# A change to a kernel

A Trainium2 kernel in Tile. Each change is traced through the code before it is run; then its result is given, and at the end why.

## The inputs

From the reference program:

~~~python
D_MODEL = 2048
BATCH = 1
SEQ = 512
DEPTH = 1
CHUNK = 64
D_MIX = D_MODEL
D_HGRN = D_MIX // 2
HGRN_HEAD_DIM = 128
HGRN_HEADS = D_HGRN // HGRN_HEAD_DIM
D_SSM = D_MIX - D_HGRN
SSM_HEAD_DIM = 64
SSM_HEADS = D_SSM // SSM_HEAD_DIM
SSM_GROUPS = 4
SSM_HPG = SSM_HEADS // SSM_GROUPS
SSM_STATE = 128
SSM_CONV = 4
SSM_CONV_DIM = D_SSM + 2 * SSM_GROUPS * SSM_STATE
D_IN_PROJ = 4 * D_HGRN + D_SSM + SSM_CONV_DIM + SSM_HEADS
D_FF = 5632
FFN_CONV = 3
N_MOD = 6
EPS = 1e-6
DT_MIN = 1e-3
DT_MAX = 1e-1
A_MIN = 1.0
A_MAX = 16.0
kernel_name = 'hybrid_hgrn2_ssd_convffn_adaln'
_first_inputs = setup_inputs
_narrow_inputs = setup_inputs
~~~

The reference program's inputs, by name, type and shape:

~~~text
x: float32 [1, 512, 2048]
c: float32 [1, 2048]
w_mod: float32 [1, 2048, 12288]
b_mod: float32 [1, 12288]
norm1_w: float32 [1, 2048]
w_in: float32 [1, 2048, 7184]
hgrn_lb: float32 [2, 1024]
hgrn_gnorm_w: float32 [1, 1024]
ssd_conv_w: float32 [1, 4, 2048]
ssd_conv_b: float32 [1, 2048]
ssd_dt_bias: float32 [1, 16]
ssd_a_log: float32 [1, 16]
ssd_d: float32 [1, 16]
ssd_norm_w: float32 [1, 1024]
w_out: float32 [1, 2048, 2048]
norm2_w: float32 [1, 2048]
ffn_w_up: float32 [1, 2048, 11264]
ffn_conv_w: float32 [1, 3, 11264]
ffn_conv_b: float32 [1, 11264]
ffn_w_down: float32 [1, 5632, 2048]
final_norm_w: float32 [2048]
~~~

## The kernel

This version passes the check below. Parts that the changes do not touch are left out, as marked.

~~~python
from contextlib import ExitStack
import concourse.bass as bass
from concourse import mybir
from concourse._compat import with_exitstack
from concourse.masks import make_identity
F32 = mybir.dt.float32
F32R = mybir.dt.float32r
I8 = mybir.dt.int8
AF = mybir.ActivationFunctionType
ALU = mybir.AluOpType
PSUM = bass.MemoryType.PSUM
P = 128
S = 512
NT = S // P
D = 2048
KT = D // P
DH = 1024
HEADS = 8
GROUPS = 4
HPG = 4
HD = 64
DFF = 5632
NF = DFF // P
EPS = 1e-6
C_Q, C_F, C_V, C_G, C_Z, C_X, C_B, C_C, C_DT = 0, 1024, 2048, 3072, 4096, 5120, 6144, 6656, 7168
SEGMENTS = ((0, 0, 2), (1, 0, 2), (2, 0, 4), (1, 2, 6), (0, 2, 8), (2, 4, 10), (1, 6, 12), (0, 8, 16), (2, 10, 16),
            (1, 12, 16))
LEVELS = (1, 2, 4, 8, 16, 32, 64)
@with_exitstack
def hybrid_block_kernel(
    ctx: ExitStack,
    tc,
    x, c, w_mod, b_mod, norm1_w, w_in, hgrn_lb, hgrn_gnorm_w, ssd_conv_w, ssd_conv_b,
    ssd_dt_bias, ssd_a_log, ssd_d, ssd_norm_w, w_out, norm2_w, ffn_w_up, ffn_conv_w,
    ffn_conv_b, ffn_w_down, final_norm_w, out,
):
# ... lines 37 to 40 left out
    cst = ctx.enter_context(tc.tile_pool(name="cst", bufs=1))
    big = ctx.enter_context(tc.tile_pool(name="big", bufs=15))
    wst = ctx.enter_context(tc.tile_pool(name="wst", bufs=6))
    modp = ctx.enter_context(tc.tile_pool(name="modp", bufs=2))
    tmp = ctx.enter_context(tc.tile_pool(name="tmp", bufs=10))
    sml = ctx.enter_context(tc.tile_pool(name="sml", bufs=3))
    psa = ctx.enter_context(tc.tile_pool(name="psa", bufs=6, space=PSUM))
    psm = ctx.enter_context(tc.tile_pool(name="psm", bufs=2, space=PSUM))
    uid = [0]
    def nm(s):
        uid[0] += 1
        return f"{s}_{uid[0]}"
    def E(dtype=F32, name="e", tag="e"):
        return big.tile([P, 2048], dtype, tag=tag, name=nm(name), bufs={"e": 12, "y": 2, "a": 2}[tag])
    def T(name="t", dtype=F32):
        return tmp.tile([P, 512], dtype, tag="t", name=nm(name))
    def ACC(name="acc"):
        return psa.tile([P, 512], F32, tag="acc", name=nm(name))
    def MIS(name="mis"):
        return psm.tile([P, 512], F32, tag="mis", name=nm(name))
    def SM(cols, name="s"):
        return sml.tile([P, cols], F32, tag=f"s{cols}", name=nm(name))
    def CT(shape, name, dtype=F32):
        return cst.tile(shape, dtype, tag=name, name=name)
    V, A, G, PE = nc.vector, nc.scalar, nc.gpsimd, nc.tensor
    def bc(ap, shape):
        return ap.unsqueeze(len(ap.shape)).broadcast_to(shape)
    ident = CT([P, P], "ident")
    make_identity(nc, ident)
    ones = CT([P, P], "ones")
    V.memset(ones, 1.0)
    tri = CT([P, P], "tri")
    G.affine_select(out=tri, in_=ones, pattern=[[1, P]], base=0, channel_multiplier=-1,
                    compare_op=ALU.is_ge, fill=0.0)
    tri64 = CT([P, P], "tri64")
    V.tensor_copy(out=tri64, in_=tri)
    V.memset(tri64[0:64, 64:128], 0.0)
    suf = CT([P, P], "suf")
    G.affine_select(out=suf, in_=ones, pattern=[[-1, P]], base=-1, channel_multiplier=1,
                    compare_op=ALU.is_ge, fill=0.0)
    l1m = CT([P, P], "l1m")
    V.memset(l1m, 0.0)
    V.tensor_copy(out=l1m[0:64, 0:64], in_=suf[0:64, 0:64])
    V.tensor_scalar(out=l1m[64:128, 64:128], in0=tri[64:128, 64:128], scalar1=-1.0, scalar2=None, op0=ALU.mult)
    expo = CT([P, 32], "expo")
    V.memset(expo, -0.5)
    lmask = {}
    one8 = tmp.tile([P, 256], I8, tag="t", name="one8")
    V.memset(one8, 1)
    for h in LEVELS:
        nb = P // (2 * h)
        m = CT([P, 256], f"lm{h}", I8)
        G.affine_select(out=m, in_=one8, pattern=[[0, 4], [-2 * h, nb], [0, h]], base=0,
                        channel_multiplier=1, compare_op=ALU.is_ge, fill=0.0)
        G.affine_select(out=m, in_=m, pattern=[[0, 4], [2 * h, nb], [0, h]], base=h - 1,
                        channel_multiplier=-1, compare_op=ALU.is_ge, fill=0.0)
        lmask[h] = m
    def vec_t(parts, name, q=nc.gpsimd):
        rows = T(name + "r")
        n = sum(k for _, k in parts)
        r = 0
        for ap, k in parts:
            q.dma_start(out=rows[r:r + k, 0:P], in_=ap)
            r += k
        ps = MIS()
        PE.transpose(out=ps[:, 0:n], in_=rows[0:n, 0:P], identity=ident[0:n, 0:n])
        t = CT([P, n], name)
        V.tensor_copy(out=t, in_=ps[:, 0:n])
        return t
    def r1(ap):
        return ap.rearrange("o (r p) -> (o r) p", p=P)
    def r2(ap):
        return ap.rearrange("o w (r p) -> (o w r) p", p=P)
    cT = vec_t([(r1(c), KT)], "cT", nc.sync)
    csig = SM(KT)
    A.activation(out=csig, in_=cT, func=AF.Sigmoid)
    V.tensor_tensor(out=cT, in0=cT, in1=csig, op=ALU.mult)
    def wchunk(dram, k0, nk, pieces):
        raw = wst.tile([P, 2, 512], F32, tag="raw", name=nm("raw"))
        hi = wst.tile([P, 2, 512], F32R, tag="hi", name=nm("whi"), bufs=2)
        lo = wst.tile([P, 2, 512], F32R, tag="lo", name=nm("wlo"), bufs=2)
        o = w = 0
        parts = []
        for c0, n in pieces:
            nc.sync.dma_start(
                out=raw[:, 0:nk, o:o + n],
                in_=dram[k0 * P:(k0 + nk) * P, c0:c0 + n].rearrange("(k p) n -> p k n", p=P))
            if n < P:
                shp = [P, nk, P // n, n]
                parts.append((hi[:, 0:nk, o:o + P].rearrange("p k (r n) -> p k r n", n=n),
                              lo[:, 0:nk, o:o + P].rearrange("p k (r n) -> p k r n", n=n),
                              raw[:, 0:nk, o:o + n].unsqueeze(2).broadcast_to(shp)))
            else:
                w = o + n
            o += n
        if w:
            parts.insert(0, (hi[:, 0:nk, 0:w], lo[:, 0:nk, 0:w], raw[:, 0:nk, 0:w]))
        with tc.high_priority(offset=600):
            for h_, l_, r_ in parts:
                A.copy(out=h_, in_=r_)
                V.tensor_tensor(out=l_, in0=r_, in1=h_.bitcast(F32), op=ALU.subtract)
        return hi, lo
    def mm3(ps, lh, ll, rh, rl, first, last):
        PE.matmul(out=ps, lhsT=lh, rhs=rh, start=first, stop=False)
        PE.matmul(out=ps, lhsT=lh, rhs=rl, start=False, stop=False)
        PE.matmul(out=ps, lhsT=ll, rhs=rh, start=False, stop=last)
    modT = CT([P, 64], "modT")
    MCOL = {0: 0, 1: 16, 3: 32, 4: 48}
    def mod_unit(part, j2):
        u = part * 8 + j2
        acc = modp.tile([P, 512], F32, tag="macc", name=nm("macc"))[:, 0:256]
        for q in range(4):
            m = wst.tile([P, 4, 256], F32, tag="raw", name=nm("m"))
            nc.sync.dma_start(out=m, in_=wmod[q * 512:(q + 1) * 512, u * 256:(u + 1) * 256].rearrange(
                "(k p) n -> p k n", p=P))
            for k in range(4):
                kt = 4 * q + k
                if kt == 0:
                    V.tensor_scalar(out=acc, in0=m[:, k, :], scalar1=cT[:, kt:kt + 1], scalar2=None, op0=ALU.mult)
                else:
                    V.scalar_tensor_tensor(out=acc, in0=m[:, k, :], scalar=cT[:, kt:kt + 1], in1=acc,
                                           op0=ALU.mult, op1=ALU.add)
            if q < 3:
                yield
        ps = MIS()
        if part in (2, 5):
            PE.matmul(out=ps[:, 0:256], lhsT=ones, rhs=acc, start=True, stop=True)
            g = gates[part][:, j2 * 256:(j2 + 1) * 256]
            V.tensor_tensor(out=g, in0=g, in1=ps[:, 0:256], op=ALU.add)
        else:
            for i in range(2):
                PE.matmul(out=ps[:, i:i + 1], lhsT=acc[:, i * P:(i + 1) * P], rhs=ones[:, 0:1], start=True, stop=True)
            k = 2 * j2
            o = MCOL[part] + k
            V.tensor_tensor(out=modT[:, o:o + 2], in0=ps[:, 0:2], in1=bT[:, part * 16 + k:part * 16 + k + 2],
                            op=ALU.add)
            if part == 4:
                V.scalar_tensor_tensor(out=modT[:, o:o + 2], in0=modT[:, o:o + 2], scalar=1.0, in1=n2T[:, k:k + 2],
                                       op0=ALU.add, op1=ALU.mult)
        yield
    bg = []
    rate, credit = [0], [0]
    def tick(n=None):
        credit[0] += rate[0] if n is None else n
        while credit[0] >= 1:
            credit[0] -= 1
            while bg:
                if next(bg[0], "end") == "end":
                    bg.pop(0)
                else:
                    break
    def mod_pair(j2):
        acc = modp.tile([P, 512], F32, tag="macc", name=nm("macc"))
        for q in range(8):
            m = wst.tile([P, 2, 512], F32, tag="raw", name=nm("m"))
# ... lines 196 to 199 left out
            for k in range(2):
                kt = 2 * q + k
                if kt == 0:
                    V.tensor_scalar(out=acc, in0=m[:, k, :], scalar1=cT[:, kt:kt + 1], scalar2=None, op0=ALU.mult)
                else:
                    V.scalar_tensor_tensor(out=acc, in0=m[:, k, :], scalar=cT[:, kt:kt + 1], in1=acc,
                                           op0=ALU.mult, op1=ALU.add)
            yield
        with tc.high_priority(offset=3000):
            ps = MIS()
            for i in range(4):
                PE.matmul(out=ps[:, i:i + 1], lhsT=acc[:, i * P:(i + 1) * P], rhs=ones[:, 0:1], start=True, stop=True)
            k = 2 * j2
            V.tensor_tensor(out=modT[:, 16 + k:18 + k], in0=ps[:, 0:2], in1=bT[:, 16 + k:18 + k], op=ALU.add)
            V.scalar_tensor_tensor(out=modT[:, 16 + k:18 + k], in0=modT[:, 16 + k:18 + k], scalar=1.0,
                                   in1=n1T[:, k:k + 2], op0=ALU.add, op1=ALU.mult)
            V.tensor_tensor(out=modT[:, k:k + 2], in0=ps[:, 2:4], in1=bT[:, k:k + 2], op=ALU.add)
            make_h1(k)
            make_h1(k + 1)
    gates = {}
    def gate_tile(part):
        g = E(name="gate", tag="a")
        nc.scalar.dma_start(out=g, in_=b_mod[0, part * D:(part + 1) * D].partition_broadcast(P))
        gates[part] = g
    def mod_row(part, j2):
        acc = mod_acc(part * 8 + j2)
        ps = MIS()
        PE.matmul(out=ps[:, 0:256], lhsT=ones, rhs=acc, start=True, stop=True)
        g = gates[part][:, j2 * 256:(j2 + 1) * 256]
        V.tensor_tensor(out=g, in0=g, in1=ps[:, 0:256], op=ALU.add)
    def rstd_of(ssq, n, width):
        ms = SM(n, "ms")
        V.tensor_scalar(out=ms, in0=ssq, scalar1=1.0 / width, scalar2=EPS, op0=ALU.mult, op1=ALU.add)
        r = SM(n, "rstd")
        G.tensor_tensor(out=r, in0=ms, in1=expo[:, 0:n], op=ALU.pow)
        return r
    def rstd_bcast(rs):
        ps = MIS()
        for t in range(NT):
            PE.matmul(out=ps[:, t * P:(t + 1) * P], lhsT=rs[:, t:t + 1].broadcast_to([P, P]), rhs=ident,
                      start=True, stop=True)
        b = T("rstdb")
        A.copy(out=b, in_=ps)
        return b
    def transposed_one(src, dst, k0, t, evac, n=4):
        ps = MIS()
        for j in range(n):
            PE.transpose(out=ps[:, j * P:(j + 1) * P], in_=src[:, (k0 + j) * P:(k0 + j + 1) * P], identity=ident)
        o = dst.rearrange("p (j s) -> p j s", j=4)[:, k0 % 4:k0 % 4 + n, t * P:(t + 1) * P]
        i = ps[:, 0:n * P].rearrange("p (j s) -> p j s", j=n)
        if evac % 2:
            A.copy(out=o, in_=i)
        else:
            V.tensor_copy(out=o, in_=i)
    def modulate(src, kt, rb, a, sh, hi, lo):
        t = T("hm")
        V.scalar_tensor_tensor(out=t, in0=src, scalar=a, in1=rb, op0=ALU.mult, op1=ALU.mult)
        A.activation(out=hi, in_=t, func=AF.Identity, bias=sh)
        V.scalar_tensor_tensor(out=lo, in0=t, scalar=sh, in1=hi.bitcast(F32), op0=ALU.add, op1=ALU.subtract)
    xs_ = [E(name="x") for _ in range(NT)]
    xT = [E(name="xT", tag="a" if q == 3 else "e") for q in range(4)]
    def x_load(t):
        nc.sync.dma_start(out=xs_[t], in_=xd[t * P:(t + 1) * P, :])
    def x_norm(t):
        sq = SM(1, "sq")
        A.activation(out=xbc[t].rearrange("p b s -> p (b s)"), in_=xs_[t], func=AF.Square, accum_out=sq)
        r = rstd_of(sq, 1, D)
        V.tensor_scalar(out=xs_[t], in0=xs_[t], scalar1=r, scalar2=None, op0=ALU.mult)
        for q in range(4):
            transposed_one(xs_[t], xT[q], 4 * q, t, 1)
    p1 = vec_t([(r1(b_mod), 96), (r1(norm1_w), 16), (r1(norm2_w), 16)], "p1")
    bT, n1T, n2T = p1[:, 0:96], p1[:, 96:112], p1[:, 112:128]
    p2 = vec_t([(r1(hgrn_gnorm_w), 8), (r1(ssd_norm_w), 8), (r2(ssd_conv_w), 64), (r1(ssd_conv_b), 16),
                (hgrn_lb.rearrange("l (r p) -> (l r) p", p=P), 16)], "p2")
    gnT, snT, cwT, cbT = p2[:, 0:8], p2[:, 8:16], p2[:, 16:80], p2[:, 80:96]
    lb0, lb1 = p2[:, 96:104], p2[:, 104:112]
    lmx = SM(8)
    V.tensor_tensor(out=lmx, in0=lb0, in1=lb1, op=ALU.max)
    lbT, omlT = CT([P, 8], "lbT"), CT([P, 8], "omlT")
    le0, le1 = SM(8), SM(8)
    V.tensor_tensor(out=le0, in0=lb0, in1=lmx, op=ALU.subtract)
    V.tensor_tensor(out=le1, in0=lb1, in1=lmx, op=ALU.subtract)
    A.activation(out=le0, in_=le0, func=AF.Exp)
    A.activation(out=le1, in_=le1, func=AF.Exp)
    V.tensor_tensor(out=le1, in0=le1, in1=le0, op=ALU.add)
    V.reciprocal(out=le1, in_=le1)
    V.tensor_tensor(out=lbT, in0=le0, in1=le1, op=ALU.mult)
    V.tensor_scalar(out=omlT, in0=lbT, scalar1=-1.0, scalar2=1.0, op0=ALU.mult, op1=ALU.add)
    dtb = CT([16, 1], "dtb")
    nc.gpsimd.dma_start(out=dtb, in_=ssd_dt_bias.rearrange("o h -> h o"))
    an = CT([16, 1], "an")
    nc.gpsimd.dma_start(out=an, in_=ssd_a_log.rearrange("o h -> h o"))
    A.activation(out=an, in_=an, func=AF.Exp)
    V.tensor_scalar(out=an, in0=an, scalar1=-1.0, scalar2=None, op0=ALU.mult)
    dskip = CT([P, 16], "dskip")
    nc.gpsimd.dma_start(out=dskip, in_=ssd_d[0].partition_broadcast(P))
    hhi = [None] * KT
    hlo = [None] * KT
    htiles = {}
    def h_slot(kt):
        q, j = divmod(kt, 4)
        if j == 0:
            htiles[q] = (E(F32R, "hhi"), E(F32R, "hlo"))
        hi, lo = htiles[q]
        hhi[kt], hlo[kt] = hi[:, j * 512:(j + 1) * 512], lo[:, j * 512:(j + 1) * 512]
    def make_h1(kt):
        h_slot(kt)
        t = T("hm")
        src = xT[kt // 4][:, (kt % 4) * 512:(kt % 4 + 1) * 512]
        A.activation(out=t, in_=src, func=AF.Identity, scale=modT[:, 16 + kt:17 + kt], bias=modT[:, kt:kt + 1])
        A.copy(out=hhi[kt], in_=t)
        V.tensor_tensor(out=hlo[kt], in0=t, in1=hhi[kt].bitcast(F32), op=ALU.subtract)
    def make_h2(kt, src, rb):
        h_slot(kt)
        modulate(src, kt, rb, modT[:, 48 + kt:49 + kt], modT[:, 32 + kt:33 + kt], hhi[kt], hlo[kt])
    ytile = []
    def yv(t):
        return ytile[t // 2].rearrange("p (t f) -> p t f", t=2)[:, t % 2, :]
    xbc = {}
    def ssd_block(ps, g, which):
        ch = {0: 2 * g, 1: 2 * g + 1, 2: 8 + g, 3: 12 + g}[which]
        y = T("cy")
        A.activation(out=y, in_=ps, func=AF.Identity, scale=cwT[:, 48 + ch:49 + ch], bias=cbT[:, ch:ch + 1])
        for k in (1, 2, 3):
            V.scalar_tensor_tensor(out=y[:, k:], in0=ps[:, :S - k], scalar=cwT[:, (3 - k) * 16 + ch:(3 - k) * 16 + ch + 1],
                                   in1=y[:, k:], op0=ALU.mult, op1=ALU.add)
        sg = T("csg")
        A.activation(out=sg, in_=y, func=AF.Sigmoid)
        V.tensor_tensor(out=xbc[g][:, which, :], in0=y, in1=sg, op=ALU.mult)
    drm = ctx.enter_context(tc.tile_pool(name="drm", bufs=1, space=bass.MemoryType.DRAM))
    acrow = drm.tile([64, P], F32, tag="acrow", name="acrow")
    dtt = CT([P, 64], "dtt")
    dta = CT([P, 64], "dta")
    negb = CT([P, 16, 4, 2], "negb")
    e3 = CT([P, 3, 64], "e3")
    def ssd_dt(ps):
        n = 16
        xb, r, e, z, z2, p = (T(s) for s in ("xb", "re", "en", "zz", "z2", "pp"))
        xb, r, e, z, z2, p = (t[0:n, :] for t in (xb, r, e, z, z2, p))
        A.activation(out=xb, in_=ps[0:n, :], func=AF.Identity, bias=dtb)
        V.scalar_tensor_tensor(out=e, in0=xb, scalar=-1.0, in1=xb, op0=ALU.mult, op1=ALU.min)
        A.activation(out=e, in_=e, func=AF.Exp)
        V.tensor_scalar(out=z, in0=e, scalar1=2.0, scalar2=None, op0=ALU.add)
        V.reciprocal(out=z, in_=z)
        V.tensor_tensor(out=z, in0=z, in1=e, op=ALU.mult)
        V.tensor_tensor(out=z2, in0=z, in1=z, op=ALU.mult)
        V.tensor_scalar(out=p, in0=z2, scalar1=1.0 / 19, scalar2=None, op0=ALU.mult)
        for k in (17, 15, 13, 11, 9, 7, 5, 3):
            V.scalar_tensor_tensor(out=p, in0=p, scalar=1.0 / k, in1=z2, op0=ALU.add, op1=ALU.mult)
        V.scalar_tensor_tensor(out=p, in0=p, scalar=1.0, in1=z, op0=ALU.add, op1=ALU.mult)
        V.tensor_scalar(out=r, in0=xb, scalar1=0.0, scalar2=None, op0=ALU.max)
        V.scalar_tensor_tensor(out=r, in0=p, scalar=2.0, in1=r, op0=ALU.mult, op1=ALU.add)
        V.tensor_scalar(out=xb, in0=r, scalar1=an, scalar2=None, op0=ALU.mult)
        pt = MIS()
        for t in range(NT):
            PE.transpose(out=pt[:, t * 16:(t + 1) * 16], in_=r[:, t * P:(t + 1) * P], identity=ident[0:16, 0:16])
            PE.transpose(out=pt[:, 64 + t * 16:64 + (t + 1) * 16], in_=xb[:, t * P:(t + 1) * P], identity=ident[0:16, 0:16])
        V.tensor_copy(out=dtt, in_=pt[:, 0:64])
        V.tensor_copy(out=dta, in_=pt[:, 64:128])
        pc = MIS()
        for i, m in enumerate((tri, suf, ones, tri64, l1m)):
            PE.matmul(out=pc[:, i * 64:(i + 1) * 64], lhsT=m, rhs=dta, start=True, stop=True)
        A.activation(out=e3.rearrange("p a b -> p (a b)"), in_=pc[:, 0:192], func=AF.Exp)
        V.tensor_scalar(out=negb[:, :, :, 0].rearrange("p h c -> p c h"),
                        in0=pc[:, 192:256].rearrange("p (c h) -> p c h", h=16),
                        scalar1=-1.0, scalar2=None, op0=ALU.mult)
        V.tensor_copy(out=negb[:, :, :, 1].rearrange("p h c -> p c h"),
                      in_=pc[:, 256:320].rearrange("p (c h) -> p c h", h=16))
        pr = MIS()
        PE.matmul(out=pr[0:64, 0:P], lhsT=dta, rhs=tri64, start=True, stop=True)
        ar = T("acr")
        V.tensor_copy(out=ar[0:64, 0:P], in_=pr[0:64, 0:P])
        nc.gpsimd.dma_start(out=acrow, in_=ar[0:64, 0:P])
    def ssd_mix(g):
        xb = xbc[g]
        eac = e3[:, 0, :].rearrange("p (c h) -> p c h", h=16)
        dec = e3[:, 1, :].rearrange("p (c h) -> p c h", h=16)
        cdb = e3[:, 2, :].rearrange("p (c h) -> p c h", h=16)
        dt3 = dtt.rearrange("p (c h) -> p c h", h=16)
        hs = slice(4 * g, 4 * g + 4)
        if not ytile:
# ... lines 381 to 384 left out
        def ycols(cp):
            return ytile[cp].rearrange("p (t f) -> p t f", t=2)[:, :, g * 256:(g + 1) * 256]
        def h4(ap):
            return ap.rearrange("p c (h f) -> p c h f", h=4)
        ps = MIS()
        for t in range(NT):
            PE.matmul(out=ps[:, t * P:(t + 1) * P], lhsT=xb[:, 2, t * P:(t + 1) * P],
                      rhs=xb[:, 3, t * P:(t + 1) * P], start=True, stop=True)
            yield 0
        cbm = T("cbm")
        V.tensor_tensor(out=cbm.rearrange("p (c t) -> p c t", c=4), in0=ps.rearrange("p (c t) -> p c t", c=4),
                        in1=tri.unsqueeze(1).broadcast_to([P, 4, P]), op=ALU.mult)
        mt = {}
        def decay(h):
            hh = 4 * g + h
            m = mt[h] = T("mm")
            nc.gpsimd.dma_start(out=m.rearrange("p (c t) -> p c t", c=4),
                                in_=acrow.rearrange("(c h) t -> h c t", h=16)[hh].partition_broadcast(P))
            m8 = m.rearrange("p (a t) -> p a t", a=8)
            V.tensor_tensor(out=m8, in0=m8, in1=bc(negb[:, hh, :, :].rearrange("p c b -> p (c b)"), [P, 8, 64]),
                            op=ALU.add)
            V.tensor_scalar(out=m, in0=m, scalar1=0.0, scalar2=None, op0=ALU.min)
            A.activation(out=m, in_=m, func=AF.Exp)
            V.tensor_tensor(out=m, in0=m, in1=cbm, op=ALU.mult)
        decay(0)
        for cp in range(2):
            ps = MIS()
            for cc in range(2):
                for b in range(2):
                    t = 2 * cp + cc
                    PE.transpose(out=ps[:, cc * 256 + b * P:cc * 256 + (b + 1) * P], in_=xb[:, b, t * P:(t + 1) * P],
                                 identity=ident)
                    yield 0
            xv = ps.rearrange("p (c h f) -> p c h f", c=2, h=4)
# ... lines 419 to 421 left out
            V.tensor_tensor(out=h4(ycols(cp)), in0=xv,
                            in1=bc(dskip[:, hs].unsqueeze(1).broadcast_to([P, 2, 4]), shp), op=ALU.mult)
            V.tensor_tensor(out=h4(xdec[:, c2, :]), in0=h4(xdt[:, c2, :]), in1=bc(dec[:, c2, hs], shp), op=ALU.mult)
        bt = xb[:, 2, :].rearrange("p (c n) -> p c n", c=4)
        ps = MIS()
        for t in range(NT):
            PE.transpose(out=ps[:, t * P:(t + 1) * P], in_=xb[:, 2, t * P:(t + 1) * P], identity=ident)
            yield 0
        A.copy(out=bt, in_=ps.rearrange("p (c f) -> p c f", c=4))
        yield 3
        hst = []
        pst = None
        for cch in range(3):
            if cch % 2 == 0:
                pst = MIS()
            pc = pst[:, (cch % 2) * 256:(cch % 2 + 1) * 256]
            PE.matmul(out=pc, lhsT=bt[:, cch, :], rhs=xdec[:, cch, :], start=True, stop=True)
            yield 0
            hn = xb[:, cch // 2, (cch % 2) * 256:(cch % 2 + 1) * 256]
            if cch == 0:
                V.tensor_copy(out=hn, in_=pc)
# ... lines 443 to 447 left out
        for h in range(4):
            if h < 3:
                decay(h + 1)
            ps = MIS()
            for cch in range(4):
                PE.matmul(out=ps[:, cch * HD:(cch + 1) * HD], lhsT=mt[h][:, cch * P:(cch + 1) * P],
                          rhs=xdt[:, cch, h * HD:(h + 1) * HD], start=True, stop=True)
                yield 0
# ... lines 456 to 459 left out
            if h < 3:
                ps = MIS()
                cch = h + 1
                PE.matmul(out=ps[:, 0:256], lhsT=xb[:, 3, cch * P:(cch + 1) * P], rhs=hst[h], start=True, stop=True)
                t = T("yo")[:, 0:256]
                V.tensor_tensor(out=t.rearrange("p (h f) -> p h f", h=4),
# ... lines 466 to 473 left out
    def ov(t):
        return otile[t // 2].rearrange("p (t f) -> p t f", t=2)[:, t % 2, :]
    def hgrn_f(ps, h, f, k):
        A.activation(out=f, in_=ps, func=AF.Sigmoid)
        V.tensor_scalar(out=f, in0=f, scalar1=omlT[:, h:h + 1], scalar2=lbT[:, h:h + 1], op0=ALU.mult, op1=ALU.add)
        A.activation(out=k, in_=ps, func=AF.Sigmoid, scale=-1.0)
        V.tensor_scalar(out=k, in0=k, scalar1=omlT[:, h:h + 1], scalar2=None, op0=ALU.mult)
    def hgrn_q(ps):
        q = T("q")
        A.activation(out=q, in_=ps, func=AF.Sigmoid)
        V.tensor_tensor(out=q, in0=q, in1=ps, op=ALU.mult)
        return q
    def hgrn_mix(h, f, k, q):
        vt = vtiles[h // 4].rearrange("p (c n) -> p c n", c=4)[:, :, (h % 4) * P:(h % 4 + 1) * P]
        ps = MIS()
# ... lines 489 to 493 left out
        V.tensor_tensor(out=att.rearrange("p (c t) -> p c t", c=4), in0=ps.rearrange("p (c t) -> p c t", c=4),
                        in1=ident.unsqueeze(1).broadcast_to([P, 4, P]), op=ALU.mult)
        V.tensor_tensor(out=q, in0=q, in1=f, op=ALU.mult)
        yield 2
        tcur = f
        for lv in LEVELS:
            nb = S // (2 * lv)
            ps = MIS()
            npc = P // (2 * lv)
            qv = q.rearrange("p (b two j) -> p b two j", two=2, j=lv)
            kv = k.rearrange("p (b two j) -> p b two j", two=2, j=lv)
            for cch in range(4):
                PE.matmul(out=ps[:, cch * 64:(cch + 1) * 64], lhsT=k[:, cch * P:(cch + 1) * P],
                          rhs=qv[:, cch * npc:(cch + 1) * npc, 1, :], start=True, stop=True)
                if cch < 3:
                    yield 0
            tv = tcur.rearrange("p (b two) -> p b two", two=2)
            V.tensor_tensor(out=qv[:, :, 1, :], in0=qv[:, :, 1, :], in1=bc(tv[:, :, 0], [P, nb, lv]), op=ALU.mult)
            V.tensor_tensor(out=kv[:, :, 0, :], in0=kv[:, :, 0, :], in1=bc(tv[:, :, 1], [P, nb, lv]), op=ALU.mult)
            av = att.rearrange("p (b two j) -> p b two j", two=2, j=lv)[:, :, 1, :]
            V.copy_predicated(out=av, mask=lmask[lv].rearrange("p (b j) -> p b j", j=lv),
                              data=ps[:, 0:256].rearrange("p (b j) -> p b j", j=lv))
            V.tensor_tensor(out=tv[:, :, 0], in0=tv[:, :, 0], in1=tv[:, :, 1], op=ALU.mult)
            tcur = tv[:, :, 0]
            yield 2
        kt_ = T("Kt")[:, 0:3 * P]
        ps = MIS()
        for cch in range(3):
            PE.transpose(out=ps[:, cch * P:(cch + 1) * P], in_=k[:, cch * P:(cch + 1) * P], identity=ident)
            yield 0
        A.copy(out=kt_, in_=ps[:, 0:3 * P])
        yield 1
        ps = MIS()
        for cch in range(3):
            sl = slice(cch * P, (cch + 1) * P)
            PE.matmul(out=ps[:, sl], lhsT=kt_[:, sl], rhs=vt[:, cch, :], start=True, stop=True)
            yield 0
        st = T("st")
        V.tensor_copy(out=st[:, 0:P], in_=ps[:, 0:P])
        for cch in (1, 2):
            V.scalar_tensor_tensor(out=st[:, cch * P:(cch + 1) * P], in0=st[:, (cch - 1) * P:cch * P],
                                   scalar=tcur[:, cch:cch + 1], in1=ps[:, cch * P:(cch + 1) * P],
                                   op0=ALU.mult, op1=ALU.add)
        po = MIS()
        for cch in range(4):
            sl = slice(cch * P, (cch + 1) * P)
            PE.matmul(out=po[:, sl], lhsT=att[:, sl], rhs=vt[:, cch, :], start=True, stop=(cch == 0))
            yield 0
            if cch > 0:
                PE.matmul(out=po[:, sl], lhsT=q[:, sl], rhs=st[:, (cch - 1) * P:cch * P], start=False, stop=True)
                yield 0
        if not otile:
            otile.extend([E(name="o"), E(name="o")])
        for cp in range(2):
            A.copy(out=otile[cp].rearrange("p (t f) -> p t f", t=2)[:, :, h * P:(h + 1) * P],
                   in_=po[:, cp * 256:(cp + 1) * 256].rearrange("p (t f) -> p t f", t=2))
        sq = SM(4, "osq")
        for cch in range(4):
            junk = SM(P, "junk")
            A.activation(out=junk, in_=ov(cch)[:, h * P:(h + 1) * P], func=AF.Square, accum_out=sq[:, cch:cch + 1])
        r = rstd_of(sq, 4, P)
        V.tensor_copy(out=orstd[:, h, :], in_=r)
    active, waiting = [], []
    def small(n=1):
        for g_ in active:
            g_[1] -= 1
        for _ in range(n):
            while len(active) < 2 and waiting:
                active.append([waiting.pop(0), 0])
            for g_ in active:
                if g_[1] <= 0:
                    active.remove(g_)
                    w = next(g_[0], None)
                    if w is not None:
                        g_[1] = w
                        active.append(g_)
                    break
    def drain():
        while active or waiting:
            small()
    def feat_group(pieces, blocks, chunk_src=win, kts=range(0, KT, 2), accs=None, span=(0, KT)):
        accs = accs or [ACC() for _ in blocks]
        for k0 in kts:
            hi, lo = wchunk(chunk_src, k0, 2, pieces)
            tick()
            for kk in range(2):
                kt = k0 + kk
                for a_, b_ in zip(accs, blocks):
                    lh, ll = hi[:, kk, b_], lo[:, kk, b_]
                    mm3(a_, lh, ll, hhi[kt], hlo[kt], kt == span[0], kt == span[1] - 1)
                    small()
        return accs
    def tok_group(dram, c0, lhi, llo, order, w=512):
        accs = [ACC()[:, 0:w] for _ in range(NT)]
        n = len(order)
        for i in range(0, n, 2):
            hi, lo = wchunk(dram, order[i], 2, [(c0, w)])
            tick()
            for kk in range(2):
                kt = order[i] + kk
                for t in range(NT):
                    ts = slice(t * P, (t + 1) * P)
                    mm3(accs[t], lhi[kt][:, ts], llo[kt][:, ts], hi[:, kk, 0:w], lo[:, kk, 0:w],
                        i + kk == 0, i + kk == n - 1)
                    small()
        return accs
    def bl(i):
        return slice(i * P, (i + 1) * P)
    sets = {
        0: [([(C_X, 256), (C_B, P), (C_C, P)], [(0, 0), (0, 1), (0, 2), (0, 3)]),
            ([(C_X + 256, 256)], [(1, 0), (1, 1)])],
        1: [([(C_X + 512, 256), (C_B + 2 * P, P), (C_C + 2 * P, P)], [(2, 0), (2, 1), (2, 2), (2, 3)]),
            ([(C_B + P, P), (C_C + P, P)], [(1, 2), (1, 3)])],
        2: [([(C_X + 768, 256), (C_B + 3 * P, P), (C_C + 3 * P, P)], [(3, 0), (3, 1), (3, 2), (3, 3)]),
            ([(C_DT, 16)], [None])],
    }
    for g in range(4):
        xbc[g] = E(name="xbc").rearrange("p (b s) -> p b s", b=4)
    dtraw = T("dtraw")[0:16, :]
    steps = [(p, q) for p in range(8) for q in range(9)]
    gens = [mod_pair(p) for p in range(8)]
    def advance(p, q=8):
        while steps and steps[0] <= (p, q):
            next(gens[steps.pop(0)[0]], None)
    x_load(0)
    x_load(1)
    advance(0, 0)
    x_load(2)
    advance(0, 1)
    x_load(3)
    for t in range(NT):
        x_norm(t)
        advance(0, 2 + t)
    seen = set()
    n_piece = 0
    for st, k0, k1 in SEGMENTS:
        accs = [[ACC() for _ in b] for _, b in sets[st]]
        for ka in range(k0, k1, 2):
            advance(ka // 2)
            for (pieces, blocks), ac in zip(sets[st], accs):
                feat_group(pieces, [bl(i) for i in range(len(blocks))], kts=[ka], accs=ac, span=(k0, k1))
            n_piece += 1
            tgt = n_piece * 3
            advance(*divmod(9 + tgt, 9))
        for (_, blocks), ac in zip(sets[st], accs):
            for b_, a_ in zip(blocks, ac):
                src, d_ = (a_[0:16, :], dtraw) if b_ is None else (a_, xbc[b_[0]][:, b_[1], :])
                if st not in seen:
                    A.copy(out=d_, in_=src)
                else:
                    V.tensor_tensor(out=d_, in0=d_, in1=src, op=ALU.add)
                if k1 == KT and b_ is not None:
                    ssd_block(d_, *b_)
        if k1 == KT and st == 2:
            ssd_dt(dtraw)
        seen.add(st)
    for g in (0, 3, 2, 1):
        waiting.append(ssd_mix(g))
    for grp in range(2):
        accs = tok_group(win, C_V + 512 * grp, hhi, hlo, list(range(KT)))
        vt = E(name="v")
        vtiles[grp] = vt
        for t in range(NT):
            A.copy(out=vt[:, t * 512:(t + 1) * 512], in_=accs[t])
    bg.extend(mod_unit(4, j) for j in range(8))
    for pr in range(4):
# ... lines 660 to 670 left out
    for j in range(2):
        accs = tok_group(win, C_Z + 512 * j, hhi, hlo, list(range(KT)))
        ysq = SM(8, "ysq")
        for t in range(NT):
            sg = T("zs")
            A.activation(out=sg, in_=accs[t], func=AF.Sigmoid)
            V.tensor_tensor(out=sg, in0=sg, in1=accs[t], op=ALU.mult)
            yo = yv(t)[:, j * 512:(j + 1) * 512]
            V.tensor_tensor(out=yo, in0=yo, in1=sg, op=ALU.mult)
            for i in range(2):
                A.activation(out=sg[:, 0:256], in_=yo[:, i * 256:(i + 1) * 256], func=AF.Square,
                             accum_out=ysq[:, 2 * t + i:2 * t + i + 1])
        r = rstd_of(ysq, 8, 256)
        for t in range(NT):
            yo = yv(t)[:, j * 512:(j + 1) * 512]
            for i in range(2):
                V.tensor_scalar(out=yo[:, i * 256:(i + 1) * 256], in0=yo[:, i * 256:(i + 1) * 256],
                                scalar1=r[:, 2 * t + i:2 * t + i + 1], scalar2=None, op0=ALU.mult)
    mhi, mlo = [None] * KT, [None] * KT
    mt_ = {}
    def make_mix(kt):
        q, j = divmod(kt, 4)
        if q not in mt_:
            mt_[q] = (E(F32R, "mhi"), E(F32R, "mlo"))
        hi, lo = mt_[q][0][:, j * 512:(j + 1) * 512], mt_[q][1][:, j * 512:(j + 1) * 512]
        mhi[kt], mlo[kt] = hi, lo
        src, col, w = (ov, kt, gnT[:, kt:kt + 1]) if kt < 8 else (yv, kt - 8, snT[:, kt - 8:kt - 7])
        ps = MIS()
        for t in range(NT):
            PE.transpose(out=ps[:, t * P:(t + 1) * P], in_=src(t)[:, col * P:(col + 1) * P], identity=ident)
        A.activation(out=hi, in_=ps, func=AF.Copy, scale=w)
        V.scalar_tensor_tensor(out=lo, in0=ps, scalar=w, in1=hi.bitcast(F32), op0=ALU.mult, op1=ALU.subtract)
    for j in range(2):
        accs = tok_group(win, C_G + 512 * j, hhi, hlo, list(range(KT)))
        if j:
            drain()
        for kt in range(8 + 4 * j, 12 + 4 * j):
            make_mix(kt)
        for t in range(NT):
            sg = T("gs")
            A.activation(out=sg, in_=accs[t], func=AF.Sigmoid)
            V.tensor_tensor(out=sg, in0=sg, in1=accs[t], op=ALU.mult)
            for i in range(4):
# ... lines 714 to 718 left out
    for kt in range(8):
        make_mix(kt)
    x1 = []
    for t in range(NT):
        x1t = E(name="x1")
        nc.sync.dma_start(out=x1t, in_=xd[t * P:(t + 1) * P, :])
        x1.append(x1t)
    x1T = []
    ssq2 = CT([P, 4, 5], "ssq2")
    for q in range(4):
        x1T.append(E(name="x1T", tag=("y", "y", "a", "e")[q]))
# ... lines 730 to 740 left out
    V.tensor_reduce(out=ssqs, in_=ssq2, op=ALU.add, axis=mybir.AxisListType.X)
    rb = rstd_bcast(rstd_of(ssqs, 4, D))
    for kt in range(KT):
# ... lines 744 to 750 left out
        ps = MIS()
        PE.transpose(out=ps[:, 0:2 * NF], in_=rows[0:2 * NF, 0:P], identity=ident[0:2 * NF, 0:2 * NF])
        V.tensor_copy(out=fcw[:, i * 2 * NF:(i + 1) * 2 * NF], in_=ps[:, 0:2 * NF])
    rows = T("fr")
    nc.scalar.dma_start(out=rows[0:2 * NF, 0:P], in_=r1(ffn_conv_b))
    ps = MIS()
    PE.transpose(out=ps[:, 0:2 * NF], in_=rows[0:2 * NF, 0:P], identity=ident[0:2 * NF, 0:2 * NF])
    V.tensor_copy(out=fcb, in_=ps[:, 0:2 * NF])
# ... lines 759 to 762 left out
    def conv3(ps, ch):
        y = T("fy")
        A.activation(out=y, in_=ps, func=AF.Identity, scale=fcw[:, 4 * NF + ch:4 * NF + ch + 1], bias=fcb[:, ch:ch + 1])
        V.scalar_tensor_tensor(out=y[:, 1:], in0=ps[:, :S - 1], scalar=fcw[:, 2 * NF + ch:2 * NF + ch + 1], in1=y[:, 1:],
                               op0=ALU.mult, op1=ALU.add)
        V.scalar_tensor_tensor(out=y[:, 2:], in0=ps[:, :S - 2], scalar=fcw[:, ch:ch + 1], in1=y[:, 2:],
                               op0=ALU.mult, op1=ALU.add)
        return y
# ... lines 771 to 783 left out
    def down(p):
        for q in range(4):
            accs = tok_group(wdn, q * 512, ahi, alo, list(range(4 * p, 4 * p + 4)))
            cs = slice(q * 512, (q + 1) * 512)
            for t in range(NT):
                m = T("g2")
                V.tensor_tensor(out=m, in0=accs[t], in1=gates[5][:, cs], op=ALU.mult)
                V.tensor_tensor(out=x1[t][:, cs], in0=x1[t][:, cs], in1=m, op=ALU.add)
    def down_last(p):
        whi, wlo = [], []
        for q in range(4):
            whi.append(E(F32R, "dhi").rearrange("p (k n) -> p k n", k=4))
            wlo.append(E(F32R, "dlo").rearrange("p (k n) -> p k n", k=4))
            for h in range(2):
                raw = wst.tile([P, 2, 512], F32, tag="raw", name=nm("raw"))
# ... lines 799 to 829 left out
    NP = NF // 4
# ... lines 831 to 840 left out
_INS = ['x', 'c', 'w_mod', 'b_mod', 'norm1_w', 'w_in', 'hgrn_lb', 'hgrn_gnorm_w', 'ssd_conv_w', 'ssd_conv_b',
        'ssd_dt_bias', 'ssd_a_log', 'ssd_d', 'ssd_norm_w', 'w_out', 'norm2_w', 'ffn_w_up', 'ffn_conv_w',
        'ffn_conv_b', 'ffn_w_down', 'final_norm_w']
_OUTS = [((1, 512, 2048), 'float32')]
def kernel(**inputs):
# ... lines 846 to 851 left out
    for name in _INS:
        a = _np.ascontiguousarray(inputs[name])
        arrays[f"in_{name}_dram"] = a
        args.append(nc.dram_tensor(f"in_{name}_dram", a.shape, mybir.dt.from_np(a.dtype), kind="ExternalInput").ap())
    for i, (shape, dtype) in enumerate(_OUTS):
        import numpy as np
        args.append(nc.dram_tensor(f"out_{i}_dram", shape, mybir.dt.from_np(np.dtype(dtype)), kind="ExternalOutput").ap())
# ... lines 859 to 863 left out
~~~

## The check

Each version is built for the chip and then run in the instruction-level simulator with its race detector on. The run must end, and the outputs must be finite and agree with the reference within bounds. A version can fail by a data race, a semaphore race, a deadlock, NaN or inf, wrong values, a read of memory that it has not written, or a refusal by the build. The simulator fills memory that was never written with NaN and refuses most reads of bytes that still belong to an earlier tile. Tile gives a tile its slot at its first write; tiles of one tag take their slots in the order in which the code first writes them, while other ready work may be reordered; a deadlock over slots is found when the kernel is built.

## Change 1, to the kernel above

~~~diff
--- before.py
+++ after.py
@@ -84,17 +84,6 @@
     V.tensor_scalar(out=l1m[64:128, 64:128], in0=tri[64:128, 64:128], scalar1=-1.0, scalar2=None, op0=ALU.mult)
     expo = CT([P, 32], "expo")
     V.memset(expo, -0.5)
-    lmask = {}
-    one8 = tmp.tile([P, 256], I8, tag="t", name="one8")
-    V.memset(one8, 1)
-    for h in LEVELS:
-        nb = P // (2 * h)
-        m = CT([P, 256], f"lm{h}", I8)
-        G.affine_select(out=m, in_=one8, pattern=[[0, 4], [-2 * h, nb], [0, h]], base=0,
-                        channel_multiplier=1, compare_op=ALU.is_ge, fill=0.0)
-        G.affine_select(out=m, in_=m, pattern=[[0, 4], [2 * h, nb], [0, h]], base=h - 1,
-                        channel_multiplier=-1, compare_op=ALU.is_ge, fill=0.0)
-        lmask[h] = m
     def vec_t(parts, name, q=nc.gpsimd):
         rows = T(name + "r")
         n = sum(k for _, k in parts)
@@ -115,6 +104,8 @@
     csig = SM(KT)
     A.activation(out=csig, in_=cT, func=AF.Sigmoid)
     V.tensor_tensor(out=cT, in0=cT, in1=csig, op=ALU.mult)
+    p1 = vec_t([(r1(b_mod), 96), (r1(norm1_w), 16), (r1(norm2_w), 16)], "p1")
+    bT, n1T, n2T = p1[:, 0:96], p1[:, 96:112], p1[:, 112:128]
     def wchunk(dram, k0, nk, pieces):
         raw = wst.tile([P, 2, 512], F32, tag="raw", name=nm("raw"))
         hi = wst.tile([P, 2, 512], F32R, tag="hi", name=nm("whi"), bufs=2)
@@ -258,41 +249,13 @@
         V.scalar_tensor_tensor(out=lo, in0=t, scalar=sh, in1=hi.bitcast(F32), op0=ALU.add, op1=ALU.subtract)
     xs_ = [E(name="x") for _ in range(NT)]
     xT = [E(name="xT", tag="a" if q == 3 else "e") for q in range(4)]
+    ssq1 = SM(4, "ssq1")
     def x_load(t):
         nc.sync.dma_start(out=xs_[t], in_=xd[t * P:(t + 1) * P, :])
     def x_norm(t):
-        sq = SM(1, "sq")
-        A.activation(out=xbc[t].rearrange("p b s -> p (b s)"), in_=xs_[t], func=AF.Square, accum_out=sq)
-        r = rstd_of(sq, 1, D)
-        V.tensor_scalar(out=xs_[t], in0=xs_[t], scalar1=r, scalar2=None, op0=ALU.mult)
         for q in range(4):
-            transposed_one(xs_[t], xT[q], 4 * q, t, 1)
-    p1 = vec_t([(r1(b_mod), 96), (r1(norm1_w), 16), (r1(norm2_w), 16)], "p1")
-    bT, n1T, n2T = p1[:, 0:96], p1[:, 96:112], p1[:, 112:128]
-    p2 = vec_t([(r1(hgrn_gnorm_w), 8), (r1(ssd_norm_w), 8), (r2(ssd_conv_w), 64), (r1(ssd_conv_b), 16),
-                (hgrn_lb.rearrange("l (r p) -> (l r) p", p=P), 16)], "p2")
-    gnT, snT, cwT, cbT = p2[:, 0:8], p2[:, 8:16], p2[:, 16:80], p2[:, 80:96]
-    lb0, lb1 = p2[:, 96:104], p2[:, 104:112]
-    lmx = SM(8)
-    V.tensor_tensor(out=lmx, in0=lb0, in1=lb1, op=ALU.max)
-    lbT, omlT = CT([P, 8], "lbT"), CT([P, 8], "omlT")
-    le0, le1 = SM(8), SM(8)
-    V.tensor_tensor(out=le0, in0=lb0, in1=lmx, op=ALU.subtract)
-    V.tensor_tensor(out=le1, in0=lb1, in1=lmx, op=ALU.subtract)
-    A.activation(out=le0, in_=le0, func=AF.Exp)
-    A.activation(out=le1, in_=le1, func=AF.Exp)
-    V.tensor_tensor(out=le1, in0=le1, in1=le0, op=ALU.add)
-    V.reciprocal(out=le1, in_=le1)
-    V.tensor_tensor(out=lbT, in0=le0, in1=le1, op=ALU.mult)
-    V.tensor_scalar(out=omlT, in0=lbT, scalar1=-1.0, scalar2=1.0, op0=ALU.mult, op1=ALU.add)
-    dtb = CT([16, 1], "dtb")
-    nc.gpsimd.dma_start(out=dtb, in_=ssd_dt_bias.rearrange("o h -> h o"))
-    an = CT([16, 1], "an")
-    nc.gpsimd.dma_start(out=an, in_=ssd_a_log.rearrange("o h -> h o"))
-    A.activation(out=an, in_=an, func=AF.Exp)
-    V.tensor_scalar(out=an, in0=an, scalar1=-1.0, scalar2=None, op0=ALU.mult)
-    dskip = CT([P, 16], "dskip")
-    nc.gpsimd.dma_start(out=dskip, in_=ssd_d[0].partition_broadcast(P))
+            transposed_one(xs_[t], xT[q], 4 * q, t, q)
+        A.activation(out=xbc[t].rearrange("p b s -> p (b s)"), in_=xs_[t], func=AF.Square, accum_out=ssq1[:, t:t + 1])
     hhi = [None] * KT
     hlo = [None] * KT
     htiles = {}
@@ -304,11 +267,8 @@
         hhi[kt], hlo[kt] = hi[:, j * 512:(j + 1) * 512], lo[:, j * 512:(j + 1) * 512]
     def make_h1(kt):
         h_slot(kt)
-        t = T("hm")
         src = xT[kt // 4][:, (kt % 4) * 512:(kt % 4 + 1) * 512]
-        A.activation(out=t, in_=src, func=AF.Identity, scale=modT[:, 16 + kt:17 + kt], bias=modT[:, kt:kt + 1])
-        A.copy(out=hhi[kt], in_=t)
-        V.tensor_tensor(out=hlo[kt], in0=t, in1=hhi[kt].bitcast(F32), op=ALU.subtract)
+        modulate(src, kt, rb1[0], modT[:, 16 + kt:17 + kt], modT[:, kt:kt + 1], hhi[kt], hlo[kt])
     def make_h2(kt, src, rb):
         h_slot(kt)
         modulate(src, kt, rb, modT[:, 48 + kt:49 + kt], modT[:, 32 + kt:33 + kt], hhi[kt], hlo[kt])
@@ -332,11 +292,14 @@
     dta = CT([P, 64], "dta")
     negb = CT([P, 16, 4, 2], "negb")
     e3 = CT([P, 3, 64], "e3")
-    def ssd_dt(ps):
-        n = 16
-        xb, r, e, z, z2, p = (T(s) for s in ("xb", "re", "en", "zz", "z2", "pp"))
-        xb, r, e, z, z2, p = (t[0:n, :] for t in (xb, r, e, z, z2, p))
-        A.activation(out=xb, in_=ps[0:n, :], func=AF.Identity, bias=dtb)
+    def ssd_dt(src):
+        pt = MIS()
+        for t in range(NT):
+            PE.transpose(out=pt[:, t * 16:(t + 1) * 16], in_=src[0:16, t * P:(t + 1) * P], identity=ident[0:16, 0:16])
+        xb, e, z, z2, p = (SM(64, s_) for s_ in ("xb", "en", "zz", "z2", "pp"))
+        def c4(t_):
+            return t_.rearrange("p (c h) -> p c h", c=4)
+        V.tensor_tensor(out=c4(xb), in0=c4(pt[:, 0:64]), in1=dtb.unsqueeze(1).broadcast_to([P, 4, 16]), op=ALU.add)
         V.scalar_tensor_tensor(out=e, in0=xb, scalar=-1.0, in1=xb, op0=ALU.mult, op1=ALU.min)
         A.activation(out=e, in_=e, func=AF.Exp)
         V.tensor_scalar(out=z, in0=e, scalar1=2.0, scalar2=None, op0=ALU.add)
@@ -347,15 +310,9 @@
         for k in (17, 15, 13, 11, 9, 7, 5, 3):
             V.scalar_tensor_tensor(out=p, in0=p, scalar=1.0 / k, in1=z2, op0=ALU.add, op1=ALU.mult)
         V.scalar_tensor_tensor(out=p, in0=p, scalar=1.0, in1=z, op0=ALU.add, op1=ALU.mult)
-        V.tensor_scalar(out=r, in0=xb, scalar1=0.0, scalar2=None, op0=ALU.max)
-        V.scalar_tensor_tensor(out=r, in0=p, scalar=2.0, in1=r, op0=ALU.mult, op1=ALU.add)
-        V.tensor_scalar(out=xb, in0=r, scalar1=an, scalar2=None, op0=ALU.mult)
-        pt = MIS()
-        for t in range(NT):
-            PE.transpose(out=pt[:, t * 16:(t + 1) * 16], in_=r[:, t * P:(t + 1) * P], identity=ident[0:16, 0:16])
-            PE.transpose(out=pt[:, 64 + t * 16:64 + (t + 1) * 16], in_=xb[:, t * P:(t + 1) * P], identity=ident[0:16, 0:16])
-        V.tensor_copy(out=dtt, in_=pt[:, 0:64])
-        V.tensor_copy(out=dta, in_=pt[:, 64:128])
+        V.tensor_scalar(out=xb, in0=xb, scalar1=0.0, scalar2=None, op0=ALU.max)
+        V.scalar_tensor_tensor(out=dtt, in0=p, scalar=2.0, in1=xb, op0=ALU.mult, op1=ALU.add)
+        V.tensor_tensor(out=c4(dta), in0=c4(dtt), in1=an.unsqueeze(1).broadcast_to([P, 4, 16]), op=ALU.mult)
         pc = MIS()
         for i, m in enumerate((tri, suf, ones, tri64, l1m)):
             PE.matmul(out=pc[:, i * 64:(i + 1) * 64], lhsT=m, rhs=dta, start=True, stop=True)
@@ -599,6 +556,18 @@
         return accs
     def bl(i):
         return slice(i * P, (i + 1) * P)
+    lmask = {}
+    def level_masks():
+        one8 = tmp.tile([P, 256], I8, tag="t", name="one8")
+        V.memset(one8, 1)
+        for h in LEVELS:
+            nb = P // (2 * h)
+            m = CT([P, 256], f"lm{h}", I8)
+            G.affine_select(out=m, in_=one8, pattern=[[0, 4], [-2 * h, nb], [0, h]], base=0,
+                            channel_multiplier=1, compare_op=ALU.is_ge, fill=0.0)
+            G.affine_select(out=m, in_=m, pattern=[[0, 4], [2 * h, nb], [0, h]], base=h - 1,
+                            channel_multiplier=-1, compare_op=ALU.is_ge, fill=0.0)
+            lmask[h] = m
     sets = {
         0: [([(C_X, 256), (C_B, P), (C_C, P)], [(0, 0), (0, 1), (0, 2), (0, 3)]),
             ([(C_X + 256, 256)], [(1, 0), (1, 1)])],
@@ -624,6 +593,33 @@
     for t in range(NT):
         x_norm(t)
         advance(0, 2 + t)
+    rb1 = [rstd_bcast(rstd_of(ssq1, 4, D))]
+    level_masks()
+    advance(0, 8)
+    p2 = vec_t([(r1(hgrn_gnorm_w), 8), (r1(ssd_norm_w), 8), (r2(ssd_conv_w), 64), (r1(ssd_conv_b), 16),
+                (hgrn_lb.rearrange("l (r p) -> (l r) p", p=P), 16)], "p2")
+    gnT, snT, cwT, cbT = p2[:, 0:8], p2[:, 8:16], p2[:, 16:80], p2[:, 80:96]
+    lb0, lb1 = p2[:, 96:104], p2[:, 104:112]
+    lmx = SM(8)
+    V.tensor_tensor(out=lmx, in0=lb0, in1=lb1, op=ALU.max)
+    lbT, omlT = CT([P, 8], "lbT"), CT([P, 8], "omlT")
+    le0, le1 = SM(8), SM(8)
+    V.tensor_tensor(out=le0, in0=lb0, in1=lmx, op=ALU.subtract)
+    V.tensor_tensor(out=le1, in0=lb1, in1=lmx, op=ALU.subtract)
+    A.activation(out=le0, in_=le0, func=AF.Exp)
+    A.activation(out=le1, in_=le1, func=AF.Exp)
+    V.tensor_tensor(out=le1, in0=le1, in1=le0, op=ALU.add)
+    V.reciprocal(out=le1, in_=le1)
+    V.tensor_tensor(out=lbT, in0=le0, in1=le1, op=ALU.mult)
+    V.tensor_scalar(out=omlT, in0=lbT, scalar1=-1.0, scalar2=1.0, op0=ALU.mult, op1=ALU.add)
+    dtb = CT([P, 16], "dtb")
+    nc.gpsimd.dma_start(out=dtb, in_=ssd_dt_bias[0].partition_broadcast(P))
+    an = CT([P, 16], "an")
+    nc.gpsimd.dma_start(out=an, in_=ssd_a_log[0].partition_broadcast(P))
+    A.activation(out=an, in_=an, func=AF.Exp)
+    V.tensor_scalar(out=an, in0=an, scalar1=-1.0, scalar2=None, op0=ALU.mult)
+    dskip = CT([P, 16], "dskip")
+    nc.gpsimd.dma_start(out=dskip, in_=ssd_d[0].partition_broadcast(P))
     seen = set()
     n_piece = 0
     for st, k0, k1 in SEGMENTS:
~~~

### Trace

1. The diff, hunk by hunk.
 - Hunk 1 removes the `lmask` build (`one8` in tag `t`, seven `lm{h}` tiles in `cst`).
 - Hunk 2 moves `p1`, `bT`, `n1T`, `n2T` up behind `cT`.
 - Hunk 3 adds `ssq1 = SM(4, "ssq1")` (pool `sml`, tag `s4`), rewrites `x_norm` to transpose raw x with alternating evacuation and to write its sum of squares to `ssq1[:, t:t + 1]`, and removes `p1`, `p2`, `lbT`, `omlT`, `dtb`, `an`, `dskip`.
 - Hunk 4 makes `make_h1` call `modulate` with `rb1[0]`.
 - Hunks 5 and 6 rewrite `ssd_dt`: three-dimensional views, five work tiles from `SM(64, ...)` (tag `s64`), `dtt` and `dta` written directly.
 - Hunk 7 defines `level_masks()`.
 - Hunk 8 adds `rb1`, the call of `level_masks()`, `advance(0, 8)`, and the moved `p2` block with `dtb` and `an` now `[P, 16]`.

2. Names: is any name read before it is bound? `rb1` is first read in `make_h1`, reached by the ninth `next` of `mod_pair(0)`: eight yields for q = 0..7, then the tail. Before `rb1` the code runs `advance(0, 0)`, `advance(0, 1)` and `advance(0, 2 + t)` with t up to 3, so steps (0,0) to (0,5) only, six calls. The tail is step (0,8), run by `advance(0, 8)`, one statement after `rb1` and `level_masks()`. The tail also reads `bT` and `n1T`, now bound earlier by hunk 2. `cwT` and `cbT` are read by `ssd_block` in the segment loop, after the `p2` block. `lmask` is read in `hgrn_mix`, later still. All bound in time.

3. `x_norm`: the old code scaled `xs_[t]` before transposing; the new one transposes raw x and later multiplies by `rb1` in `modulate`: `in0=src, scalar=a, in1=rb, op0=mult, op1=mult`, then bias `sh`. The value is x·a·rstd + sh, as before. `rstd_bcast` puts rs[:, t] over columns t*128 to t*128+127, matching the `t * P` placement of `transposed_one`. For q = 1 and 3 evacuation is `A.copy`, for 0 and 2 `V.tensor_copy`; both engines may read PSUM. Values hold.

4. Big pool, tag `e`, 12 slots: 4 of `xs_`, 3 of `xT` (the fourth has tag `a`), 4 of `xbc` make 11. `hhi` for q = 0 takes the twelfth; `hlo` needs an `xs_` to go. Is every reader of `xs_[0]` able to finish without `hlo`? Its readers are the sixteen transposes split over q and the Square, none of which reads an h tile. The Square writes `xbc[t]`, which is already counted. So a slot comes free.

5. Tag `s4`, 3 slots: `ssq1`, then `ms`, then `rstd` of `rstd_of(ssq1, 4, D)`. At the write of `rstd` three tiles are live, exactly 3. `ssq1` ends at the `ms` write, `ms` at the pow, `rstd` at the four matmuls. Fits.

6. Tag `t`, 10 slots: `rb1[0]` stays until the last `make_h1`, kt = 15. `dtraw` stays from its first `A.copy` to `ssd_dt`. That leaves 8 for `hm`, `cy`, `csg`, `one8`, `p2r`, which are short-lived. No tile of these needs more than two at once, so eight suffice.

7. `ssd_dt` operands. `src` is `dtraw`, 16 partitions by 512; four transposes with `ident[0:16, 0:16]` put [128, 16] blocks in `pt[:, 0:64]`, column c*16+h. `c4(xb)` is [P, 4, 16], and `dtb.unsqueeze(1).broadcast_to([P, 4, 16])` matches. One PSUM input on the Vector add, which is allowed; the Trainium skill (PSUM) says at most one tensor input may come from PSUM. The output is SBUF. `dtt` and `dta` keep the (c h) layout read by `dt3` and the `pc` matmuls. The signs and the softplus series are unchanged.

8. The work tiles: `xb, e, z, z2, p = (SM(64, s_) for s_ in (...))`. `SM` is `sml.tile([P, cols], F32, tag=f"s{cols}", ...)` from `tile_pool(name="sml", bufs=3)`, with no `bufs` override. So all five share tag `s64` with 3 slots; the old code used `T`, tag `t`, with 10. Do more than three live at once? First writes by hand:
 - `xb`: slot 0, at the bias add.
 - `e`: slot 1, `out=e, in0=xb`.
 - `z`: slot 2, `out=z, in0=e, scalar1=2.0`.
 - `z = 1/z`, then `V.tensor_tensor(out=z, in0=z, in1=e, op=ALU.mult)`: the last reader of `e`.
 - `z2`: `V.tensor_tensor(out=z2, in0=z, in1=z)`. It must wait for `e`, whose accessors are all done, so it gets slot 1.
 - `p`: `V.tensor_scalar(out=p, in0=z2, scalar1=1.0 / 19, ...)`. It needs one of slots 0, 1, 2.

9. Who holds the three slots at the first write of `p`? Slot 0, `xb`: still read by `V.tensor_scalar(out=xb, in0=xb, scalar1=0.0, ..., op0=ALU.max)` and by `V.scalar_tensor_tensor(out=dtt, in0=p, scalar=2.0, in1=xb, ...)`. The first of these could run early, but the second reads `p`, so `xb` cannot be released before `p` exists. Slot 2, `z`: still read by `V.scalar_tensor_tensor(out=p, in0=p, scalar=1.0, in1=z, ...)`, again after `p`. Slot 1, `z2`: read by eight Horner steps `in0=p, ..., in1=z2`, each after `p`. Every possible release depends on an instruction that depends on the first write of `p`. That is a cycle over slots.

10. Can reordering or another schedule break it? A slot is taken at first write, and a release waits for all accessors of its tile, so no order of other ready work frees `xb`, `z` or `z2`. All lines from the `xb` add to the `dtt` write are printed, in the original or in the diff. No other tile uses `s64` in the printed lines, and another would only make it tighter. The cycle stands for all schedules.

11. Remaining places, briefly. `dtb` and `an` as [P, 16] are loaded by `partition_broadcast` like `dskip`; `an` is Exp then negated before `ssd_dt`. `SM(8)` keeps three live tiles, `lmx`, `le0`, `le1`: exactly 3. `level_masks` writes each `lm{h}` before `hgrn_mix` reads it. No operand refusal appears in the added lines, so nothing printed stops the build before its slot assignment.

12. Weighing: the five-tile set of `ssd_dt` on a three-slot tag is the one fault found and is certain on every schedule; the fourth live tile, `p`, never gets a slot. The forecast is a deadlock over slots in pool `sml`, tag `s64`, reported when the kernel is built.

Verdict before the run: it deadlocks (chance of passing: 3 in 100).

### Result

The version deadlocked.

~~~text
DeadlockException: Deadlock detected!
Tile pp_357_2022 (needed by I-2030, InstTensorScalarPtr from kernel.py::309) is waiting for a slot of tag 's64' of pool 'sml' (bufs=3); all of that tag's slots are held by xb_353_2018, z2_356_2021, zz_355_2020.
Tile v_459_2646 (needed by I-2647, InstTensorCopy from kernel.py::653) is waiting for a slot of tag 'e' of pool 'big' (bufs=12); all of that tag's slots are held by hhi_134_754, hhi_207_1182, hhi_281_1618, hhi_50_326, hlo_135_755, hlo_208_1183, hlo_282_1619, hlo_51_327, xbc_15_134, xbc_16_135, xbc_17_136, xbc_18_137.
Tile whi_477_2747 (needed by I-2750, InstTensorCopy from kernel.py::131) is waiting for a slot of tag 'hi' of pool 'wst' (bufs=2); all of that tag's slots are held by whi_465_2656, whi_473_2707.
Tile acc_462_2653 (needed by I-2669, InstMatmult from kernel.py::135) is waiting for a slot of tag 'acc' of pool 'psa' (bufs=6); all of that tag's slots are held by acc_391_2219, acc_392_2220, acc_393_2221, acc_394_2222, acc_460_2651, acc_461_2652.
Tile raw_521_3049 (needed by I-3052, InstDMACopy from kernel.py::116) is waiting for a slot of tag 'raw' of pool 'wst' (bufs=6); all of that tag's slots are held by raw_476_2746, raw_483_2789, raw_492_2845, raw_497_2891, raw_502_2937, raw_507_2978.
If the tiles on a line above must be live at the same time, raise bufs= for their tag or give some of them another tag.
  line 855, in kernel: with _tile.TileContext(nc) as tc:
~~~

## Trying a fix

Steps 8 to 10 found this fault: `pp_357_2022`, needed by I-2030, waits for tag `s64` of pool `sml` (bufs=3), held by `xb_353_2018`, `zz_355_2020` and `z2_356_2021`. The repair can supply a fourth slot; tag `t` has it.

~~~diff
--- before.py
+++ after.py
@@ -297,5 +297,5 @@
         for t in range(NT):
             PE.transpose(out=pt[:, t * 16:(t + 1) * 16], in_=src[0:16, t * P:(t + 1) * P], identity=ident[0:16, 0:16])
-        xb, e, z, z2, p = (SM(64, s_) for s_ in ("xb", "en", "zz", "z2", "pp"))
+        xb, e, z, z2, p = (T(s_)[:, 0:64] for s_ in ("xb", "en", "zz", "z2", "pp"))
         def c4(t_):
             return t_.rearrange("p (c h) -> p c h", c=4)
~~~

Tag `t` has ten slots. Even with `dtraw` and `rb1[0]` both held, the five work tiles make seven, so `pp` finds a slot. The last `make_h1` needs nothing from `ssd_dt`. The patch adds no SBUF space and drops tag `s64`. The other lines of the message look like followers of the stopped `ssd_mix`. The remaining risk is a wrong value or a second fault that the build never reached. Chance of passing: 88 in 100.

The patched version passed the check.

The passing run confirms that the cycle over slots is gone and that no second fault sat behind it in the simulator; the patched version was not run on a chip. The patch cures the fault for the check and adds no ordering edge by hand. It gives up the small tiles of `sml`: each 64-column work tile now takes a 512-column slot of tag `t`. A fourth slot for `s64` is another place to mend, untried.

## Why change 1 failed

The deciding rule, given with the check, is that a tile takes its slot at its first write; the slot comes free only when every accessor of that tile is done. If every holder's release depends on the very write that waits, no slot therefore ever comes free.

In the original kernel the same chain drew its tiles from `T`, whose tag `t` has 10 slots, and that protected these lines.

On a chip. The build stops while the instructions are being ordered, so no program exists and nothing reaches a chip.

The trace in hindsight. The forecast was right. Steps 8 and 9 decided it, and step 10's claim that no ordering frees a slot agrees with the message.

Step 5 is false in "At the write of `rstd` three tiles are live, exactly 3": the last read of `ssq1` is the write of `ms`, as the step itself says next, so only `ms` and `rstd` must be live, two of 3 slots. Its verdict that they fit stands.

Step 4's twelve-slot count for tag `e` was not refuted: `hhi` and `hlo` of all four groups appear as allocated in the message. The run of the patched version bears out the verdicts of steps 2 to 7 and 11 in the simulator.

To carry over. When work tiles move from one helper to another, read the tag and `bufs` the new helper gives them, and count how many of them are live together at each first write, looking for a tile whose write every holder's release depends on.
